# A change to a kernel

A Trainium2 kernel in raw Bass. Each change is traced through the code before it is run; then its result is given, and at the end why.

## The inputs

From the reference program:

~~~python
D_MODEL = 1024
BATCH = 1
SEQ = 512
DEPTH = 1
N_META = 16
GRID_W = 64
MLA_HEADS = 8
MLA_NOPE = 64
MLA_ROPE = 32
MLA_V = 64
MLA_QK = MLA_NOPE + MLA_ROPE
Q_LORA = 384
KV_LORA = 256
NA_HEADS = 8
NA_HEAD_DIM = 64
NA_MAX_ROWS = 8
NA_KW = 16
D_FF = 2816
Q_BLOCK = 128
ROPE_THETA = 10000.0
EPS = 1e-6
MLA_WIDTH = MLA_HEADS * MLA_V
NA_WIDTH = NA_HEADS * NA_HEAD_DIM
IN_SPLITS = (Q_LORA, KV_LORA, MLA_ROPE, NA_WIDTH, NA_WIDTH, NA_WIDTH, D_MODEL, D_MODEL)
IN_WIDTH = Q_LORA + KV_LORA + MLA_ROPE + 3 * NA_WIDTH + 2 * D_MODEL
kernel_name = 'hybrid_mla_natten_macaron_block'
_drawn_inputs = setup_inputs
def setup_inputs(seed: int = 0) -> dict:
    key = jax.random.key(seed)
    ks = jax.random.split(key, 24)
    def dense(k, shape, fan_in):
        return jax.random.normal(k, shape, jnp.float32) * fan_in ** -0.5
    def gain(k, shape):
        return 1.0 + 0.02 * jax.random.normal(k, shape, jnp.float32)
    L = DEPTH
    return {
        'x': jax.random.normal(ks[0], (BATCH, SEQ, D_MODEL), jnp.float32),
        'meta_tokens': jax.random.normal(ks[1], (N_META, D_MODEL), jnp.float32),
        'ffn1_norm': gain(ks[2], (L, D_MODEL)),
        'ffn1_w_gate': dense(ks[3], (L, D_MODEL, D_FF), D_MODEL),
        'ffn1_w_up': dense(ks[4], (L, D_MODEL, D_FF), D_MODEL),
        'ffn1_w_down': dense(ks[5], (L, D_FF, D_MODEL), D_FF),
        'mix_norm': gain(ks[6], (L, D_MODEL)),
        'w_in': dense(ks[7], (L, D_MODEL, IN_WIDTH), D_MODEL),
        'mla_q_a_norm': gain(ks[8], (L, Q_LORA)),
        'mla_w_uq': dense(ks[9], (L, Q_LORA, MLA_HEADS * MLA_QK), Q_LORA),
        'mla_kv_a_norm': gain(ks[10], (L, KV_LORA)),
        'mla_w_ukv': dense(ks[11], (L, KV_LORA, MLA_HEADS * (MLA_NOPE + MLA_V)), KV_LORA),
        'mla_q_head_norm': gain(ks[12], (L, MLA_QK)),
        'mla_k_head_norm': gain(ks[13], (L, MLA_QK)),
        'na_q_head_norm': gain(ks[14], (L, NA_HEAD_DIM)),
        'na_k_head_norm': gain(ks[15], (L, NA_HEAD_DIM)),
        'na_rel_bias': 0.02 * jax.random.normal(ks[16], (L, NA_HEADS, 2 * NA_MAX_ROWS - 1, 2 * NA_KW - 1), jnp.float32),
        'w_branch_a': dense(ks[17], (L, MLA_WIDTH, D_MODEL), MLA_WIDTH),
        'w_branch_b': dense(ks[18], (L, NA_WIDTH, D_MODEL), NA_WIDTH),
        'w_out': dense(ks[19], (L, D_MODEL, D_MODEL), D_MODEL),
        'ffn2_norm': gain(ks[20], (L, D_MODEL)),
        'ffn2_w_gate': dense(ks[21], (L, D_MODEL, D_FF), D_MODEL),
        'ffn2_w_up': dense(ks[22], (L, D_MODEL, D_FF), D_MODEL),
        'ffn2_w_down': dense(ks[23], (L, D_FF, D_MODEL), D_FF),
    }
def setup_inputs(seed=0):
    import zlib
    import numpy as np
    out = dict(_drawn_inputs(seed))
    spreads = {}
    factors = {'ffn1_norm': 6.468,
     'mix_norm': 8.0,
     'mla_q_a_norm': 8.0,
     'mla_kv_a_norm': 8.0,
     'mla_q_head_norm': 8.0,
     'mla_k_head_norm': 8.0,
     'na_q_head_norm': 8.0,
     'na_k_head_norm': 8.0,
     'na_rel_bias': 60.853,
     'ffn2_norm': 20.24}
    for name, (base, spread) in spreads.items():
        noise = np.random.default_rng([zlib.crc32(name.encode()), seed]).standard_normal(out[name].shape)
        drawn = base * np.exp(spread * noise) if base else spread * noise
        out[name] = __import__('jax').numpy.asarray(drawn.astype(out[name].dtype))
    for name, factor in factors.items():
        out[name] = (out[name] * factor).astype(out[name].dtype)
    return out
~~~

## The kernel

This version passes the check below. Parts that the changes do not touch are left out, as marked.

~~~python
from contextlib import ExitStack
import numpy as np
import concourse.bass as bass
from concourse import mybir
F32 = mybir.dt.float32
F32R = mybir.dt.float32r
BF16 = mybir.dt.bfloat16
ALU = mybir.AluOpType
ACT = mybir.ActivationFunctionType
AX = mybir.AxisListType
P = 128
D = 1024
DK = D // P
SEQ = 512
META = 16
T = SEQ + META
HALF = T // 2
FF = 2816
FC = FF // P
EPS = 1e-6
CONSTS = 5
PIECE = 1024
SLOTS = 3
HEADS = 8
PAIRS = HEADS // 2
QK = 96
NOPE = 64
ROPE = 32
HD = 64
QL = 384 // P
KL = 256 // P
ROWS = 8
BLK = 16
NEG = -1e30
G_FFN1, G_MIX, G_FFN2, G_QA, G_KVA, G_NAQ, G_NAK, G_MQ, G_MK = 0, 8, 16, 24, 27, 29, 30, 31, 32
C_FFN1 = 0
C_LAT = C_FFN1 + 3 * FC
C_NA = C_LAT + 6
UP_W = KL * P + QL * 2 * P
NA_FIRST = ("q:0:2 S0 q:2:5 S1 q:5:8 .q S2 .vs T0 k:0:3 S3 T1 k:3:6 S4 T2 k:6:8 .k S5 T3 S6 T4 S7 PV0 T5 st .st S8 T6 "
            "v:0:5 .na S9 v:5:8 .v T7 .nb vt .vt g0:0:8 .g0")
NA_STEP = ("T8p q:0:5 S0 T9p q:5:8 .q S1 PVp k:0:4 S2 .vs T0 k:4:8 .k S3 T1 g0:0:5 S4 T2 g0:5:8 .g0 S5 T3 g1:0:5 S6 T4 "
           "g1:5:8 .g1 S7 PV0 T5 st .st S8 T6 v:0:5 .na S9 v:5:8 .v T7 .nb vt .vt g2:0:8 .g2")
M_FIRST = ("S0 .u S1 k0 .k0 S2 T0 q0 .q0 S3 .vs T1 z0 .z0 .t0 S4 .s T2 .a0 S5 T3 k1 .k1 .b0 S6 T4 q1 .q1 S7 z1 PV0 "
           ".z1 .t1 T5 S8 g0:0:3 T6 .a1 S9 g0:3:8 T7 .g0 .b1")
M_STEP = ("g0:0:3 T8p g0:3:8 .g0 S0 T9p g1:0:3 S1 .u g1:3:8 .g1 PVp S2 T0 k0 .k0 S3 .vs T1 q0 .q0 S4 .s T2 z0 .z0 .t0 S5 T3 "
# ... lines 47 to 58 stand in the diff
PARTS = {n: DK for n in ("v", "q", "k", "g0", "g1", "g2")}
STREAM = [n for order in (NA_FIRST, NA_STEP, NA_STEP, NA_LAST, M_FIRST, M_STEP, M_STEP, M_LAST)
          for n in (x.split(":")[0] for x in order.split() if x == "V0" or x.split(":")[1:2] == ["0"])]
C_STEPS = C_NA + 3
C_V = C_STEPS + STREAM.index("V0")
C_BRANCH = C_STEPS + len(STREAM)
C_OUT = C_BRANCH + DK
C_FFN2 = C_OUT + DK
# ... lines 67 to 73 stand in the diff
        work = [[(n, int(lo or 0), int(hi or 1)) for n, lo, hi in ((x + "::").split(":")[:3] for x in o.split())]
                for o in (first, step, last, DRAIN)]
        self.work = [work[0], work[1], work[1], work[2], work[3]]
        self.jobs = [[n for n, lo, hi in w if hi == PARTS.get(n, 1) or (lo, hi) == (0, 1) and n not in PARTS]
                     for w in self.work]
        self.jobs = [[n for n in names if n[0] != "."] for names in self.jobs]
        self.pieces = [[n for n in names if n in PARTS or n == "V0"] for names in self.jobs]
    def _count(self, start, i, names, name):
        here = [n for n in self.jobs[i if isinstance(i, int) else 1] if n in names]
        at = here.index(name) if name in here else len([n for n in here if n in names])
        if isinstance(i, int):
            return start + sum(n in names for step in self.jobs[:i] for n in step) + at
        per = sum(n in names for n in self.jobs[1])
        return start + sum(n in names for n in self.jobs[0]) - per + at + per * i
    def job(self, name, i):
        return self._count(self.j, i, {n for w in self.jobs for n in w}, name) + 1
    def job_before(self, name, i):
        tails = [w[w.index(name):] for w in self.jobs[:2]]
        assert isinstance(i, int) or len(tails[0]) == len(tails[1])
        return self.job(name, i - 1)
    def prior(self, name, i):
        p = psum_pair(name)
        return self._count(self.b[p], i, {n for w in self.jobs for n in w if psum_pair(n) == p}, name)
    def _place(self, start, i, steps, name):
        if isinstance(i, int):
            return start + sum(map(len, steps[:i])) + steps[i].index(name), 0
        return start + len(steps[0]) - len(steps[1]) + steps[1].index(name), len(steps[1])
    def piece(self, name, i):
        c, per = self._place(self.c, i, self.pieces, name)
        assert per % SLOTS == 0
        return c, per // SLOTS * i if per else 0
    def gate(self, name, i):
        g, per = self._place(self.g, i, [[n for n in w if n[0] == "g"] for w in self.pieces], name)
        return g + per * i if per else g
    def at(self, name, i):
        return psum_pair(name), self.job(name, i), self.prior(name, i)
    def after(self):
        every = [n for w in self.jobs for n in w]
        return ([self.b[p] + sum(psum_pair(n) == p for n in every) for p in range(4)], self.j + len(every),
                self.c + sum(map(len, self.pieces)), self.g + sum(n[0] == "g" for n in every))
def ds(start, n=1):
    return slice(start, start + n) if isinstance(start, int) else bass.ds(start, n)
def at_start(i):
    return isinstance(i, int) and i == 0
def block_at(x):
    return (0, META) if x == 0 else (META + P * (x - 1), P)
class Own:
    def __init__(self, eng, semaphore):
        self.eng, self.semaphore = eng, semaphore
        self.base = self.n = self.per = self.i = 0
    def after(self, instruction):
        instruction.then_inc(self.semaphore, 1)
        self.n += 1
        self.eng.wait_ge(self.semaphore, self.base + self.n + (self.per * self.i if self.per else 0))
    def enter(self, per, i):
        self.base, self.n, self.per, self.i = self.base + self.n, 0, per, i
    def leave(self, steps):
        assert self.n == self.per, (self.n, self.per)
        self.base, self.n, self.per = self.base + self.per * steps, 0, 0
def build(nc, weights, up_weights, xT, gains, mats, rope, mask, bias, gates, out):
    n_pieces = weights.shape[0]
    assert n_pieces == N_PIECES
    with ExitStack() as ctx:
        def sb(name, shape, dt=F32):
            return ctx.enter_context(nc.sbuf_tensor(name, shape, dt))
        def sem(name):
            return ctx.enter_context(nc.semaphore(name))
        TILE = 4 * T
        place = [nc.sbuf_base + -nc.sbuf_base % 32]
        def take(size):
            place[0] += size
            return place[0] - size
        def at(name, byte, shape, dt=F32):
            return nc.alloc_sbuf_tensor_at(name, shape, dt, offset=byte)
        h = at("h", take(8 * TILE), [P, DK, T])
        x_hi = at("x_hi", take(8 * TILE), [P, DK, T], F32R)
        x_lo = at("x_lo", take(8 * TILE), [P, DK, T], F32R)
        w_raw = at("w_raw", take(4 * SLOTS * PIECE), [P, SLOTS, PIECE])
        w_hi = at("w_hi", take(4 * SLOTS * PIECE), [P, SLOTS, PIECE], F32R)
        w_lo = at("w_lo", take(4 * SLOTS * PIECE), [P, SLOTS, PIECE], F32R)
# ... lines 154 to 228 left out
        free = [sem(f"psum_free{p}") for p in range(4)]
# ... lines 230 to 239 left out
        small_turn = sem("small_turn")
# ... lines 241 to 260 left out
        gate_stored = sem("gate_stored")
# ... lines 262 to 305 left out
        def pe_norm_sums(v, p, prior):
            wait(nc.tensor, free[p], prior)
# ... lines 308 to 317 left out
        def dve_norm(v, p, prior, g0):
            nc.vector.wait_ge(free[p], prior + 1)
            nc.vector.reciprocal(rstd[:], rms[:]).then_inc(rstd_ready, 1)
            nc.vector.wait_ge(rstd_ready, v + 1)
            for m in range(DK + 1):
                if m < DK:
                    wait(nc.vector, x_split, DK * v + m - 1)
                    nc.vector.scalar_tensor_tensor(xs[:, m % 2, :], h[:, m, :], gain[:, g0 + m:g0 + m + 1],
# ... lines 326 to 370 left out
        def act_ffn(c, b, j, f):
            def gate(i):
                nc.scalar.wait_ge(jobs, up_job(j, 0, i))
                if not (isinstance(i, int) and i == 0):
                    nc.scalar.wait_ge(free[1], up_prior(b, 1, i - 1) + 1)
                nc.scalar.activation(two(silu[:]), pair(0), ACT.Silu).then_inc(free[0], 1)
# ... lines 377 to 381 left out
            def step(i):
                split_hi(c + 1, i, down_tile_job(j, DK - 1, i - 1) if not (isinstance(i, int) and i == 1)
                         else up_job(j, 1, 0))
                gate(i)
# ... lines 386 to 389 left out
            gate(0)
# ... lines 391 to 427 left out
        def pe_latents(j, b):
# ... lines 429 to 437 left out
            for p, tiles, (last, prior) in ((2, range(QL), (3, b[3] + 1)), (3, range(QL, QL + KL), (1, b[1] + 2))):
                nc.tensor.wait_ge(free[last], prior)
# ... lines 440 to 479 left out
        def pe_na_part(name, lo, hi, at, c, i):
            p, _, prior = at
            if lo == 0:
                nc.tensor.wait_ge(free[p], prior)
                if name in PARTS:
                    nc.tensor.wait_ge(lo_done, c + 1 + 3 * i)
                elif name == "vt":
                    nc.tensor.sem_inc(small_turn, 1)
            if name == "vt":
# ... lines 489 to 494 left out
            if name == "st":
# ... lines 496 to 508 left out
        def act_na_part(name, at, c, i, n, buffers_read):
            p, job, _ = at
            nc.scalar.wait_ge(jobs, job)
            if name == "vt":
# ... lines 513 to 519 left out
            elif name == "st":
# ... lines 521 to 558 left out
        def act_gate(name, plan, i, buffer):
            (p, job, _), (c, k), g = plan.at(name, i), plan.piece(name, i), plan.gate(name, i)
            nc.scalar.wait_ge(jobs, job)
            wait(nc.scalar, gate_stored, 16 * g)
            nc.scalar.activation(two(buffer[:]), pair(p), ACT.Copy).then_inc(free[p], 1)
            split_hi(c + 3, k, job)
            nc.scalar.wait_ge(free[p], plan.prior(name, i) + 1)
            nc.scalar.dma_start(gates[ds(g)].rearrange("a p t -> (a p) t"), buffer[:]).then_inc(gate_stored, 16)
        def pe_m_part(name, at, n):
            p, _, prior = at
            kind, e = name[0], int(name[1])
            nc.tensor.wait_ge(free[p], prior)
            if name == "V0":
# ... lines 572 to 599 left out
        def act_m_part(name, at, n, buffers_read):
# ... lines 601 to 603 left out
            if name == "V0":
# ... lines 605 to 609 left out
            elif name == "V2":
# ... lines 611 to 632 left out
            nc.vector.tensor_tensor(x[rows, :], x[rows, :], rstd[rows, :], ALU.add).then_inc(done, 1)
        def dve_m_turn(at, n, e, shared):
            nc.vector.wait_ge(free[at[0]], at[2] + 1)
            if shared:
                nc.vector.wait_ge(m_key_normed, 2 * n + e)
            dve_turn(m_q[:, e, :], m_done)
            nc.vector.wait_ge(m_done, 2 * n + e + 1)
        def pool_key(n, e):
            nc.gpsimd.wait_ge(rms_read, 2 + 2 * PAIRS + 2 * (2 * n + e + 1))
            nc.gpsimd.tensor_tensor(m_k[0:QK, e, :], m_k[0:QK, e, :], rstd[0:QK, :], ALU.mult).then_inc(m_key_normed, 1)
        def act_up_hi(n):
            nc.scalar.wait_ge(up_loaded, 16 * (n + 1))
            nc.scalar.activation(up_hi[:], up_raw[:], ACT.Copy).then_inc(up_hi_done, 1)
        def dve_up_lo(n):
            nc.vector.wait_ge(up_hi_done, n + 1)
            nc.vector.tensor_tensor(up_lo[:], up_raw[:], up_hi[:], ALU.subtract).then_inc(up_split, 1)
        def pool_up_load(n, job):
            if not at_start(n):
                nc.gpsimd.wait_ge(jobs, job)
            nc.gpsimd.dma_start(up_raw[:], up_weights[n]).then_inc(up_loaded, 16)
        BEGIN = ("q", "k", "v", "st", "vt")
        def begin_at(j, b, name):
            k = BEGIN.index(name)
            return k % 4, j + 1 + k, b[k % 4] + k // 4
        def pe_begin(j, b):
            for k, name in enumerate(BEGIN):
                if name == "st":
                    nc.tensor.wait_ge(free[1], b[1] + 1)
                if name == "vt":
                    nc.tensor.wait_ge(free[2], b[2] + 1)
                pe_na_part(name, 0, PARTS.get(name, 1), begin_at(j, b, name), C_NA + k, 0)
        def act_begin(j, b):
            for k, name in enumerate(BEGIN):
                act_na_part(name, begin_at(j, b, name), C_NA + k, 0, 0, None)
                if name == "q":
                    for t in range(QL + KL):
                        nc.scalar.wait_ge(lat_normed, QL if t < QL else QL + KL)
                        nc.scalar.activation(lat_hi[:, t, :], lat[:, t, :], ACT.Copy).then_inc(lat_hi_done, 1)
        def act_rotary_squares(j_stat):
            nc.scalar.wait_ge(jobs, j_stat)
            nc.scalar.activation(sq[NOPE:QK, 0, :], rot_sq[NOPE:QK, :], ACT.Copy)
        def dve_begin(j, b):
            split_lo(C_NA + 3, 0)
            for t in range(QL + KL):
                nc.vector.wait_ge(lat_hi_done, t + 1)
                nc.vector.tensor_tensor(lat_lo[:, t, :], lat[:, t, :], lat_hi[:, t, :],
                                        ALU.subtract).then_inc(lat_split, 1)
            for k in (1, 2):
                split_lo(C_NA + 3 + k, 0)
            for second in (False, True):
                dve_na_key(begin_at(j, b, "st"), 0, second)
            dve_turn(rot_k, rot_ready)
            nc.vector.wait_ge(rot_ready, 1)
        class Sync:
            def __init__(self, name):
                self.q_hi, self.q_lo = sem(f"{name}_split_hi"), sem(f"{name}_split_lo")
                self.bias = sem(f"{name}_exp_bias")
                self.exp = sem(f"{name}_exp")
                self.prob = sem(f"{name}_prob")
                self.p_hi = sem(f"{name}_p_hi")
                self.scale = sem(f"{name}_scale")
        na_sync, m_sync = Sync("na"), Sync("mla")
        def steps(eng, body):
            body(0)
            with eng.Fori(1, PAIRS - 1) as i:
                body(i)
            body(PAIRS - 1)
        def pair_of(i):
            return i if isinstance(i, int) else 1
        def na_width(x):
            a, e = NA_KEYS[x]
            return META + P * (e - a)
        def splits_per_step(mla):
            return 5 if mla else 3
        def scores_at(mla, x, p):
            return pair(p)[0:block_at(x)[1]] if mla else ps[0:block_at(x)[1], 2 * p, 0:na_width(x)]
        def prob_at(mla, u, x):
            n = block_at(x)[1]
            return two(prob[0:n, PROB[u], :]) if mla else prob[0:n, PROB[u], 0:na_width(x)]
        def pe_attention(mla, y, plan):
# ... lines 713 to 719 stand in the diff
                elif u == 0:
                    nc.tensor.wait_ge(y.q_lo, 2 + 3 * i)
                if x == 0:
                    nc.tensor.sem_inc(small_turn, 1)
                qh, ql, kh, kl = m_s if mla else na_s
                rows = slice(0, QK) if mla else slice(HD * e, HD * e + HD)
                if mla:
                    parts = [(pair(p)[0:n, a, :], a * HALF, HALF) for a in range(2)]
                else:
                    a, z = NA_KEYS[x]
                    parts = [(ps[0:n, 2 * p, 0:META], 0, META)]
                    if x:
                        parts.append((ps[0:n, 2 * p, META:na_width(x)], META + P * a, P * (z - a)))
                for dst, k0, w in parts:
                    for k, (l, r) in enumerate(((qh, kh), (qh, kl), (ql, kh))):
                        mm = nc.tensor.matmul(dst, l[rows, q0:q0 + n], r[rows, k0:k0 + w], start=k == 0, stop=k == 2)
                mm.then_inc(jobs, 1)
            def transposes(name, i, step):
                u = int(name[1])
                x = u % 5
                n, p = block_at(x)[1], T_PAIR
                nc.tensor.wait_ge(y.prob, UNITS * step + u + 1)
                wait(nc.tensor, free[p], plan.prior(name, i))
                if x == 0:
                    nc.tensor.sem_inc(small_turn, 1)
                a, z = (0, 4) if mla else NA_KEYS[x]
                src = prob[0:n, PROB[u], :]
                for k in range(z - a):
                    nc.tensor.transpose(ps[:, 2 * p, P * k:P * k + n], src[:, META + P * k:META + P * (k + 1)],
                                        mat[0:n, 0, 0:n])
                nc.tensor.transpose(ps[0:META, 2 * p + 1, 0:n], src[:, 0:META], mat[0:n, 0, 0:n]).then_inc(jobs, 1)
            def values(name, i, step):
                e = 1 if name == "PVp" else 0
                last = "T9p" if e else "T4"
                nc.tensor.wait_ge(free[psum_pair(last)], plan.prior(last, i) + 1)
                wait(nc.tensor, free[1], plan.prior(name, i))
                if not e:
                    nc.tensor.wait_ge(y.q_lo, splits_per_step(mla) * i + 3)
                m = P if e else HD
                if mla:
                    groups = [(2, 0, 272, [(a, 0, 272) for a in range(5)]),
                              (3, 272, 256, [(a, 272, 256) for a in range(5)])]
                else:
                    groups = [(2, META, SEQ, [(0, META, SEQ)] + [
                        (1 + a, META + P * lo, P * (hi - lo)) for a, (lo, hi) in enumerate(NA_KEYS[1:])]),
                        (3, 0, META, [(0, 0, META)])]
                for bank, base, _, parts in groups:
                    for k, (a, q0, w) in enumerate(parts):
                        rows = slice(0, META if a == 0 else P)
                        hi, lo = (pm_hi[:].unsqueeze(1), pm_lo[:].unsqueeze(1)) if a == 0 else (p_hi, p_lo)
                        for t, (l, r) in enumerate(((v_hi, hi), (v_hi, lo), (v_lo, hi))):
                            mm = nc.tensor.matmul(ps[0:m, bank, q0 - base:q0 - base + w], l[rows, a, 0:m],
                                                  r[rows, max(a - 1, 0), q0:q0 + w], start=k == 0 and t == 0,
                                                  stop=k == len(parts) - 1 and t == 2)
                mm.then_inc(jobs, 1)
            def step(i):
                for name, lo, hi in plan.work[pair_of(i)]:
                    before = i - 1 if name[-1] == "p" else i
                    if name[0] == ".":
                        continue
                    if name[0] == "S":
                        scores(int(name[1]), i)
                    elif name[0] == "T":
                        transposes(name, i, before)
# ... lines 784 to 789 stand in the diff
            steps(nc.tensor, step)
            for name in ("T8p", "T9p"):
                transposes(name, PAIRS, PAIRS - 1)
            values("PVp", PAIRS, PAIRS - 1)
        def split_q_k(mla, e):
            if mla:
                return [(x[0:QK, e, :], m_s[k][0:QK, :], m_s[k + 1][0:QK, :]) for k, x in ((0, m_q), (2, m_k))]
            return [(x[:], na_s[k][:], na_s[k + 1][:]) for k, x in ((0, na_q), (2, na_k))]
        def next_free(mla, y, name, i):
            if not mla:
                return y.q_lo, 3 * i + 2
            return y.q_lo, 5 * i + (5 if name[-1] == "1" else 2)
        def act_attention(mla, y, plan):
            def split(e, i):
                if e:
                    nc.scalar.wait_ge(jobs, plan.job("S4", i))
                elif not at_start(i):
                    nc.scalar.wait_ge(jobs, plan.job_before("S9", i))
                if mla:
                    nc.scalar.wait_ge(m_key_normed, 2 * i + e + 1)
                    nc.scalar.wait_ge(m_done, 2 * i + e + 1)
                else:
                    nc.scalar.wait_ge(na_k_ready, i + 1)
                for src, hi, _ in split_q_k(mla, e):
                    nc.scalar.activation(hi, src, ACT.Copy).then_inc(y.q_hi, 1)
# ... lines 815 to 821 stand in the diff
                    nc.scalar.activation(prob_at(mla, u, x), scores_at(mla, x, p), ACT.Exp,
                                         bias=exp_bias[0:n, u:u + 1], scale=q_scale[0:n, x, e:e + 1],
                                         accum_out=exp_sum[0:n, u:u + 1]).then_inc(free[p], 1)
                else:
                    nc.scalar.activation(prob_at(mla, u, x), prob_at(mla, u, x), ACT.Exp, bias=neg_max[0:n, u:u + 1],
                                         accum_out=exp_sum[0:n, u:u + 1]).then_inc(y.exp, 1)
            def hi_of_transposed(name, i, step):
                u = int(name[1])
                x = u % 5
                (q0, n), p = block_at(x), T_PAIR
                nc.scalar.wait_ge(jobs, plan.job(name, i))
                a, z = (0, 4) if mla else NA_KEYS[x]
                if z > a:
                    nc.scalar.activation(p_hi[:, a:z, q0:q0 + n], blocks(p, z - a, n), ACT.Copy)
                nc.scalar.activation(pm_hi[:, q0:q0 + n], ps[0:META, 2 * p + 1, 0:n],
                                     ACT.Copy).then_inc(y.p_hi, 1)
            def output(name, i, pair_no):
                e = 1 if name == "PVp" else 0
                rows = slice(HD * e, HD * e + HD)
                nc.scalar.wait_ge(jobs, plan.job(name, i))
                t = pair_no + 4 if mla else pair_no
                cuts = ((2, 0, 272), (3, 272, 256)) if mla else ((2, META, SEQ), (3, 0, META))
                for k, (bank, q0, w) in enumerate(cuts):
                    ins = nc.scalar.activation(o[rows, ds(t), q0:q0 + w].rearrange("p a t -> p (a t)"),
                                               ps[rows, bank, 0:w], ACT.Copy)
                ins.then_inc(free[1], 1)
            def step(i):
                split(0, i)
                if not mla and isinstance(i, int) and i == PAIRS - 1:
                    nc.scalar.wait_ge(rot_ready, 1)
                    act_rotary_squares(plan.job("st", PAIRS - 2))
# ... lines 853 to 859 stand in the diff
                        if not at_start(i):
                            nc.scalar.wait_ge(jobs, plan.job("PVp", i))
                        nc.scalar.activation(v_hi[:], val[:, :, ds(P * i, P)], ACT.Copy).then_inc(y.q_hi, 1)
                    elif name == ".s":
                        split(1, i)
                    elif name == ".u":
                        act_up_hi(i + 1)
                    elif name[0:2] in (".a", ".b", ".n", ".t"):
                        continue
                    elif name[:2] == ".g":
                        last = isinstance(i, int) and i == PAIRS - 1
                        act_gate(name[1:], plan, i, gate_m if mla and not last else gate_na)
                    elif name in (".q", ".k", ".st", ".v", ".vt"):
                        act_na_part(name[1:], plan.at(name[1:], i),
                                    *(plan.piece(name[1:], i) if name[1:] in PARTS else (0, 0)), i + 1,
                                    next_free(mla, y, name, i))
                    elif name[0] == ".":
                        act_m_part(name[1:], plan.at(name[1:], i), i + 1 if mla else 0, next_free(mla, y, name, i))
                    elif name[0] == "S":
                        exp(int(name[1]), i)
                    elif name[0] == "T":
                        hi_of_transposed(name, i, before)
                    elif name[:2] == "PV":
                        output(name, i, before)
            steps(nc.scalar, step)
            hi_of_transposed("T8p", PAIRS, PAIRS - 1)
            hi_of_transposed("T9p", PAIRS, PAIRS - 1)
            output("PVp", PAIRS, PAIRS - 1)
        def prob_free(eng, plan, u, i):
            user = PROB_USER[u]
            if user in ("T6", "T7"):
                if not at_start(i):
                    eng.wait_ge(jobs, plan.job_before(user, i))
            elif user[-1] != "p" or not at_start(i):
                eng.wait_ge(jobs, plan.job(user, i))
        def blocks(p, count, n):
            return ps[:, 2 * p, 0:P * count].rearrange("p (k q) -> p k q", q=P)[:, :, 0:n]
        def dve_attention(mla, y, plan):
            def split(e, i):
                first = splits_per_step(mla) * i + 3 * e
                for k, (src, hi, lo) in enumerate(split_q_k(mla, e)):
                    nc.vector.wait_ge(y.q_hi, first + k + 1)
                    nc.vector.tensor_tensor(lo, src, hi, ALU.subtract).then_inc(y.q_lo, 1)
# ... lines 903 to 909 stand in the diff
                                                      negate=True))
                    nc.vector.tensor_tensor(exp_bias[0:n, u:u + 1], neg_max[0:n, u:u + 1],
                                            q_scale[0:n, x, e:e + 1], ALU.mult).then_inc(y.bias, 1)
                    return
                prob_free(nc.vector, plan, u, i)
                w = na_width(x)
                if x == 0:
                    nc.vector.tensor_scalar(prob[0:n, PROB[u], 0:w], ps[0:n, 2 * p, 0:w], q_scale[0:n, x, e:e + 1],
                                            None, ALU.mult).then_inc(free[p], 1)
                else:
                    if x == 1:
                        nc.vector.wait_ge(bias_ready, 3 * (2 * i + e) + 3)
                    at_bias = (0, 0, META + 2 * P, META + 2 * P, 2 * META + 5 * P)[x]
                    nc.vector.scalar_tensor_tensor(prob[:, PROB[u], 0:w], ps[:, 2 * p, 0:w], q_scale[:, x, e:e + 1],
                                                   na_bias[:, e, at_bias:at_bias + w], ALU.mult,
                                                   ALU.add).then_inc(free[p], 1)
                nc.vector.wait_ge(free[p], plan.prior(f"S{u}", i) + 1)
                nc.vector.tensor_reduce(neg_max[0:n, u:u + 1], prob[0:n, PROB[u], 0:w], AX.X, ALU.max,
                                        negate=True).then_inc(y.bias, 1)
            def normalise(u, i):
# ... lines 930 to 936 stand in the diff
                w = T if mla else na_width(x)
                nc.vector.tensor_scalar(prob[0:n, PROB[u], 0:w], prob[0:n, PROB[u], 0:w], exp_rec[0:n, u:u + 1], None,
                                        ALU.mult).then_inc(y.prob, 1)
            def lo_of_transposed(name, i, step):
                u = int(name[1])
                x = u % 5
                (q0, n), p = block_at(x), T_PAIR
                nc.vector.wait_ge(y.p_hi, UNITS * step + u + 1)
                a, z = (0, 4) if mla else NA_KEYS[x]
                if z > a:
                    nc.vector.tensor_tensor(p_lo[:, a:z, q0:q0 + n], blocks(p, z - a, n),
                                            p_hi[:, a:z, q0:q0 + n], ALU.subtract)
                nc.vector.tensor_tensor(pm_lo[:, q0:q0 + n], ps[0:META, 2 * p + 1, 0:n],
                                        pm_hi[:, q0:q0 + n], ALU.subtract).then_inc(free[p], 1)
            def in_order(work):
                order, later = [], []
                for name, _, _ in work:
                    if name[0] == "." and (name[1:] in PARTS or name == ".V2"):
                        later.append(name)
                        continue
                    order.append(name)
                    if name[0] == "S":
                        order, later = order + later, []
                return order + later
            def step(i):
                if not at_start(i):
                    normalise(9, i - 1)
                nc.vector.reciprocal(q_scale[:], q_rms[:]).then_inc(y.scale, 1)
                nc.vector.wait_ge(y.scale, i + 1)
                split(0, i)
                if not mla and isinstance(i, int) and i == PAIRS - 1:
                    dve_up_lo(0)
                for name in in_order(plan.work[pair_of(i)]):
                    before = i - 1 if name[-1] == "p" else i
                    if name[0] == "S":
                        u = int(name[1])
                        top(u, i)
                        if u > 0:
                            normalise(u - 1, i)
                    elif name == ".u":
                        dve_up_lo(i + 1)
                    elif name == ".vs" and not mla:
                        nc.vector.wait_ge(y.q_hi, splits_per_step(mla) * i + 3)
                        nc.vector.tensor_tensor(v_lo[:], val[:, :, ds(P * i, P)], v_hi[:],
                                                ALU.subtract).then_inc(y.q_lo, 1)
                    elif name == ".vs":
                        continue
                    elif name == ".s":
                        nc.vector.wait_ge(y.q_lo, 5 * i + 3)
                        split(1, i)
                    elif name in (".na", ".nb"):
                        dve_na_key(plan.at("st", i), i + 1, name == ".nb")
                    elif name[:2] == ".g":
                        split_lo(*ahead(plan.piece(name[1:], i)))
                    elif name[:2] in (".a", ".b"):
                        dve_m_key(plan.at("z" + name[2], i), i + 1 if mla else 0, int(name[2]), name[1] == "b", mla)
                    elif name in (".q", ".k", ".st", ".v", ".vt"):
                        if name[1:] in PARTS:
                            split_lo(*ahead(plan.piece(name[1:], i)))
                    elif name[0:2] == ".t":
                        dve_m_turn(plan.at("q" + name[2], i), i + 1 if mla else 0, int(name[2]), mla)
                    elif name == ".V2":
                        split_lo(C_V + SLOTS, 0)
                    elif name[0] == ".":
                        continue
                    elif name[0] == "T":
                        lo_of_transposed(name, i, before)
                    elif name[:2] == "PV":
                        continue
            per = 2 * UNITS + 4 if mla else UNITS
            dve.enter(per - 1, 0)
            step(0)
            dve.leave(1)
            with nc.vector.Fori(1, PAIRS - 1) as i:
                dve.enter(per, i - 1)
                step(i)
            dve.leave(PAIRS - 2)
            step(PAIRS - 1)
            normalise(9, PAIRS - 1)
            lo_of_transposed("T8p", PAIRS, PAIRS - 1)
            lo_of_transposed("T9p", PAIRS, PAIRS - 1)
        def pool_attention(y, plan):
            def step(i):
                if not isinstance(i, int):
                    pool_up_load(i + 1, plan.job_before("q1", i))
                for name, _, _ in plan.work[pair_of(i)]:
                    if name == ".vs":
# ... lines 1024 to 1073 left out
        def pool_gate_load(j_sq, j_prob):
            for m in range(DK):
                nc.gpsimd.wait_ge(gate_stored, 32 * (m + 1))
# ... lines 1077 to 1140 left out
        m_plan = Plan(*(na_plan.after()[k] for k in (1, 0, 2, 3)), M_FIRST, M_STEP, M_LAST)
# ... lines 1142 to 1231 left out
        def _(gp):
# ... lines 1233 to 1240 left out
            pool_gate_load(m_plan.job("z1", PAIRS - 2), m_plan.job("T7", PAIRS - 1))
# ... lines 1242 to 1248 left out
def ffn_pieces(gate, up, down):
    g, u, d = column_pieces(gate), column_pieces(up), down.reshape(FC, P, D)
# ... lines 1251 to 1261 left out
def mixer_pieces(a):
# ... lines 1263 to 1271 left out
    gate = np.stack([column_pieces(gates[:, :D]), column_pieces(gates[:, D:])], 1).reshape(-1, P, PIECE)
    queue = {"q": iter(q), "k": iter(k), "v": iter(v), "g": iter(gate), "V": iter(values)}
# ... lines 1274 to 1311 left out
def kernel(**inputs):
# ... lines 1313 to 1317 left out
    ffn1, ffn2 = (ffn_pieces(*(a[f"ffn{n}_w_{k}"][0] for k in ("gate", "up", "down"))) for n in (1, 2))
# ... lines 1319 to 1332 left out
    gates = nc.dram_tensor("gates", (2 * DK, P, T), F32, kind="Internal").ap()
# ... lines 1334 to 1338 left out
~~~

## The check

Each version is built for the chip and then run in the instruction-level simulator with its race detector on. The run must end, and the outputs must be finite and agree with the reference within bounds. A version can fail by a data race, a semaphore race, a deadlock, NaN or inf, wrong values, a read of memory that it has not written, or a refusal by the build. The simulator fills memory that was never written with NaN and refuses most reads of bytes that still belong to an earlier tile.

## Change 1, to the kernel above

~~~diff
--- before.py
+++ after.py
@@ -47,12 +47,11 @@
           ".a0 k1 .k1 S6 T4 .b0 q1 .q1 S7 z1 PV0 .z1 .t1 T5 S8 g2:0:3 T6 .a1 S9 g2:3:8 T7 .g2 .b1")
 NA_LAST = ("T8p S0 T9p S1 PVp k0 .k0 S2 T0 q0 .q0 S3 .vs T1 z0 .z0 .t0 S4 T2 .a0 V0 .V0 S5 T3 .b0 V1 .V1 S6 T4 V2 .V2 "
            "S7 PV0 k1 .k1 T5 S8 q1 .q1 T6 S9 T7 z1 .z1 .t1 .a1 .b1")
-M_LAST = ("g0:0:3 T8p g0:3:8 .g0 S0 T9p g1:0:1 S1 g1:1:2 PVp S2 T0 g1:2:3 S3 .vs T1 g1:3:4 S4 .s T2 g1:4:5 S5 T3 g1:5:6 S6 T4 "
-          "g1:6:7 S7 PV0 T5 g1:7:8 .g1 S8 T6 S9 T7")
+M_LAST = ("g1:0:3 T8p g1:3:8 .g1 S0 T9p g0:0:1 S1 PVp S2 T0 g0:1:2 S3 .vs T1 g0:2:3 S4 .s T2 g0:3:4 S5 T3 g0:4:5 S6 T4 "
+          "g0:5:6 S7 PV0 T5 g0:6:7 S8 T6 g0:7:8 .g0 S9 T7")
 DRAIN = "T8p T9p PVp"
-S_PAIR = {"S0": 0, "S1": 1, "S2": 0, "PVp": 1, "S3": 0, "S4": 1, "S5": 0, "S6": 1, "S7": 0, "PV0": 1,
-          "S8": 0, "S9": 1}
-T_PAIR, FILL_PAIR = 2, 3
+S_PAIR, T_PAIR = 0, 2
+ODD_PAIR = {n: 1 for n in ("PV0", "PVp", "k", "g1", "v", "g2", "k0", "k1", "V0", "V2")}
 UNITS = 10
 PROB = (0, 1, 2, 0, 1, 2, 0, 1, 2, 3)
 PROB_USER = ("T6", "T7", "T8p", "T0", "T1", "T2", "T3", "T4", "T5", "T9p")
@@ -67,7 +66,7 @@
 N_PIECES = C_FFN2 + 3 * FC
 NA_KEYS = ((0, 0), (0, 2), (0, 3), (1, 4), (2, 4))
 def psum_pair(name):
-    return S_PAIR[name] if name in S_PAIR else T_PAIR if name[0] == "T" else FILL_PAIR
+    return S_PAIR if name[0] == "S" else T_PAIR if name[0] == "T" else ODD_PAIR.get(name, 3)
 class Plan:
     def __init__(self, j, b, c, g, first, step, last):
         self.j, self.b, self.c, self.g = j, b, c, g
@@ -713,7 +712,7 @@
             def scores(u, i):
                 e, x = divmod(u, 5)
                 q0, n = block_at(x)
-                p = S_PAIR[f"S{u}"]
+                p = S_PAIR
                 wait(nc.tensor, free[p], plan.prior(f"S{u}", i))
                 if mla and x == 0:
                     nc.tensor.wait_ge(y.q_lo, 2 + 3 * e + 5 * i)
@@ -784,6 +783,10 @@
                     elif name[:2] == "PV":
                         values(name, i, before)
                     elif name in PARTS or name in ("st", "vt"):
+                        if name in ("st", "vt"):
+                            of = plan.at("k" if name == "st" else "v", i)
+                            nc.tensor.wait_ge(free[of[0]], of[2] + 1)
+                            nc.tensor.sem_inc(small_turn, 1)
                         pe_na_part(name, lo, hi, plan.at(name, i), *(plan.piece(name, i) if name in PARTS else (0, 0)))
                     else:
                         pe_m_part(name, plan.at(name, i), i + 1 if mla else 0)
@@ -815,7 +818,7 @@
             def exp(u, i):
                 e, x = divmod(u, 5)
                 n = block_at(x)[1]
-                p = S_PAIR[f"S{u}"]
+                p = S_PAIR
                 nc.scalar.wait_ge(y.bias, UNITS * i + u + 1)
                 if mla:
                     prob_free(nc.scalar, plan, u, i)
@@ -853,7 +856,7 @@
                     nc.scalar.wait_ge(gate_stored, 16 * plan.gate("g2", PAIRS - 2) + 16)
                     act_up_hi(0)
                 if mla and isinstance(i, int) and i == PAIRS - 1:
-                    nc.scalar.wait_ge(gate_stored, 16 * plan.gate("g0", i))
+                    nc.scalar.wait_ge(gate_stored, 16 * plan.gate("g1", i))
                 for name, lo, hi in plan.work[pair_of(i)]:
                     before = i - 1 if name[-1] == "p" else i
                     if name == ".vs":
@@ -903,7 +906,7 @@
             def top(u, i):
                 e, x = divmod(u, 5)
                 n = block_at(x)[1]
-                p = S_PAIR[f"S{u}"]
+                p = S_PAIR
                 nc.vector.wait_ge(jobs, plan.job(f"S{u}", i))
                 if mla:
                     dve.after(nc.vector.tensor_reduce(neg_max[0:n, u:u + 1], scores_at(mla, x, p), AX.XY, ALU.max,
@@ -930,7 +933,7 @@
                 x = u % 5
                 n = block_at(x)[1]
                 if mla:
-                    nc.vector.wait_ge(free[S_PAIR[f"S{u}"]], plan.prior(f"S{u}", i) + 1)
+                    nc.vector.wait_ge(free[S_PAIR], plan.prior(f"S{u}", i) + 1)
                 else:
                     nc.vector.wait_ge(y.exp, UNITS * i + u + 1)
                 dve.after(nc.vector.reciprocal(exp_rec[0:n, u:u + 1], exp_sum[0:n, u:u + 1]))
~~~

### Trace

1. The hunks in order.
- `M_LAST`: g1 now runs first as parts 0:3 and 3:8. g0 is spread as eight single parts from T9p to T7.
- `S_PAIR`, `ODD_PAIR`, `psum_pair`: all S jobs use pair 0 and T keeps pair 2. PV, k, g1, v, g2, k0, k1, V0 and V2 use pair 1. The rest (q, st, vt, g0, q0, q1, z0, z1, V1) uses pair 3.
- `scores`, `exp`, `top`, `normalise`: `p` and the `free` index become 0.
- PE `step`: st and vt gain a wait on the release of k or v, and a `small_turn` increment.
- ACT `step`: the wait before the last MLA step names g1.

2. Does the split of g0 still make one job and one piece? `self.jobs` takes a PARTS name when `hi == 8`. The list has `g1:3:8` and then 0:1, 1:2, 2:3, 3:4, 4:5, 5:6, 6:7, 7:8 of g0. Each part appears once. `STREAM` takes the starts, `g1:0:3` then `g0:0:1`; `pieces` takes completions, g1 then g0. The orders agree, so weight slots agree. In `mixer_pieces` the queue key "g" feeds `iter(gate)` positionally, and `gate()` indexes positionally, so the last two DRAM gates are still slots 14 and 15 by order. The numeral in the name carries no meaning there. The ACT wait `16 * plan.gate("g1", i)` equals the old value, because g1 is now the first of the step.

3. Can two jobs of one pair be open together? `prior` counts by completion, so a same-pair job between a start and its end would give a wrong prior and overwrite banks.
- NA_FIRST: q (3) closes after S2 has not yet come; k (1) spans S3, T1, S4, T2, S5, T3, S6-free ground and closes before PV0; v (1) spans only S9.
- NA_STEP: k opens after PVp. g0 (3) spans S4, T2. g1 (1) spans S6, T4 and closes before PV0. v opens after PV0.
- M_STEP: g1 (1) spans only S1 and closes before PVp; g2 opens after PV0.
- M_LAST: g0 (3) spans PVp and PV0, which are pair 1, and S and T in pairs 0 and 2. g1 closes before PVp.

The swap in `M_LAST` is what keeps this true. Correction for NA_FIRST: k closes at `k:6:8`, right after T2; it is q that spans S0 and S1. No same-pair overlap either way.

4. Counts for a looped step. `_count` with a register gives start + count(step 0) − per + at + per·i. For S: step 0 has 10, per is 10, so S4 at i=1 has prior start + 14, and at i=2 start + 24. `normalise(9, i - 1)` at i=1 gives start + 10 − 10 + 9 = start + 9, wait value start + 10: the release of S9 in step 0. For i=3 the integer branch gives start + 30 for S0. For pair 1 in NA: step 0 holds k, PV0, v = 3; step 1 holds PVp, k, g1, PV0, v, g2 = 6. PVp at i=1 gives start + 3 − 6 + 0 + 6 = start + 3, right. At i=2 start + 9, right.

5. With a single S pair, S(u+1) waits for S(u) to be consumed. Is there a cycle? In MLA the consumer is `exp(u)` on ACT, needing `y.bias` from `top(u)` and, by `prob_free`, job T(u−3) for u from 3 to 8 (for the other u a T job on the scores of the step before). PE issues T0 before S3 and T5 before S8, so the job is earlier than S(u) itself. T(u−3) needs `normalise(u-3)`, which DVE does after `top(u-2)`; that needs job S(u−2), already issued. In NA the consumer is `top(u)` on DVE, with the same T jobs. ACT items ahead of `exp(u)` follow PE items ahead of S(u). No cycle closes.

6. Does ACT's or DVE's order block at the moved `.g0`? PE: S8, T6, g0:7:8, S9. ACT: exp 8, T6, `.g0`, exp 9. DVE's `in_order` puts `.g0` after S9, so `top(9)` and `normalise(8)` come first; S9 on PE waits only for exp(8), not for the split. `act_gate` needs job g0 and the earlier DMA store, both free to finish. It closes.

7. What ordering did the single filler pair give that is now gone? st reads squares of q and k. Its pair-3 prior in step 0 is q, which is before k, so that prior alone does not order k's ACT work. The added `nc.tensor.wait_ge(free[of[0]], of[2] + 1)` covers k: `of[2]` is k's prior and +1 its release. vt transposes what `.v` writes, and its own prior is st; the same wait with v covers it. In `pe_begin` the same two waits stand on the pairs of k and v.

8. z0 and z1 have no new wait. z0's pair-3 prior is the release of q0. ACT handles `.k0` before `.q0`, and the Trainium skill's PSUM page states that the ScalarE queue is strict FIFO. Is that completion? `hi_of_transposed` puts one increment on the second of two activations and DVE then reads both, so the passing code relies on this ACT order in the checker. The same holds for k1, q1, z1. The bodies of `pe_m_part` and `act_m_part` are left out; their calls receive the pair through `at`.

9. Could a later filler overwrite operands still being read? k1 no longer waits for z0's release. `.k1` on ACT acts after job k1, and PE matmuls complete in order, so z0's matmul has read its squares. For V0 in NA_LAST writing `val` while DVE's `.vs` reads it: PE's T2 waits for T1's release, which DVE gives after `.vs`, and V0 follows T2. That T chain is unaltered.

10. PV0 and PVp write banks 2 and 3, pair 1, matching `ODD_PAIR`. k in NA_STEP opens after PVp and waits for `output`'s increment on `free[1]`. g1 before PV0 releases through ACT `.g1`, ahead of ACT's PV0. Each pair is serial, so each `free` value belongs to one job even though ACT and DVE both increment. No two engines meet in a bank.

11. `small_turn` gets extra increments from PE. Every printed use is an increment by PE; no printed line waits on it. Its declaration is printed, and the change does not touch it. `FILL_PAIR` has no remaining printed use. Operands and tile shapes do not alter, so space and legality stay as they were.

12. Forecast: the pair map, counts and piece order agree. The new access looked at most closely is st reading k's squares once k and q use different pairs; the added wait on k's release covers it. The remaining doubt lies in left-out filler bodies that might rely on a single pair, chiefly the z jobs. A pass is expected.

Verdict before the run: it passes the check (chance of passing: 85 in 100).

### Result

The version passed the check.

## Why change 1 passed

A near version deadlocked:

~~~text
DeadlockException: Deadlock detected!
simulate(): machine quiescent with 18 timeline(s) still parked — deadlock:
  core 0 I-3413: parked on SemWait { wait: SyncWait { sync_type: semaphore, id: 116, ant_name: Some("psum_free1"), wait_mode: sem_ge_imm, wait_value: Some(86), wait_reg: None }, receive_overhead_ns: 12 }
  core 0 I-6249: parked on SemWait { wait: SyncWait { sync_type: semaphore, id: 166, ant_name: Some("mla_exp_bias"), wait_mode: sem_ge_imm, wait_value: Some(32), wait_reg: None }, receive_overhead_ns: 4 }
[cut]
~~~

From that version to this one:

~~~diff
--- before.py
+++ after.py
@@ -48,6 +48,6 @@
 NA_LAST = ("T8p S0 T9p S1 PVp k0 .k0 S2 T0 q0 .q0 S3 .vs T1 z0 .z0 .t0 S4 T2 .a0 V0 .V0 S5 T3 .b0 V1 .V1 S6 T4 V2 .V2 "
            "S7 PV0 k1 .k1 T5 S8 q1 .q1 T6 S9 T7 z1 .z1 .t1 .a1 .b1")
-M_LAST = ("g0:0:3 T8p g0:3:8 .g0 S0 T9p g1:0:1 S1 g1:1:2 PVp S2 T0 g1:2:3 S3 .vs T1 g1:3:4 S4 .s T2 g1:4:5 S5 T3 g1:5:6 S6 T4 "
-          "g1:6:7 S7 PV0 T5 g1:7:8 .g1 S8 T6 S9 T7")
+M_LAST = ("g1:0:3 T8p g1:3:8 .g1 S0 T9p g0:0:1 S1 PVp S2 T0 g0:1:2 S3 .vs T1 g0:2:3 S4 .s T2 g0:3:4 S5 T3 g0:4:5 S6 T4 "
+          "g0:5:6 S7 PV0 T5 g0:6:7 S8 T6 g0:7:8 .g0 S9 T7")
 DRAIN = "T8p T9p PVp"
 S_PAIR, T_PAIR = 0, 2
@@ -857,5 +857,5 @@
                     act_up_hi(0)
                 if mla and isinstance(i, int) and i == PAIRS - 1:
-                    nc.scalar.wait_ge(gate_stored, 16 * plan.gate("g0", i))
+                    nc.scalar.wait_ge(gate_stored, 16 * plan.gate("g1", i))
                 for name, lo, hi in plan.work[pair_of(i)]:
                     before = i - 1 if name[-1] == "p" else i
~~~

The easiest break is a filler left open in `M_LAST` across another job of its own PSUM pair. `_count` ranks a name by its completed part, but `pe_na_part` waits `free[p]` for that prior at `lo == 0`. `psum_pair` now puts PVp, PV0 and g1 on pair 1.

The near version kept `g1:0:1` ahead of `PVp` and finished with `g1:7:8` after `PV0`. The prior of g1 therefore counts the releases of both, while PE issues both only after that wait. PE can never go on.

The message fits: `psum_free1` is awaited at 86, likely by PE at `g1:0:1`. `mla_exp_bias` at 32 is `UNITS * i + u + 1` with i=3, u=1. That is the exponential of S1, the next score job, which was never issued.

The passing order closes g1 before S0 and spreads g0, on pair 3. No other pair 3 job stands in `M_LAST`, so its prior is already met by earlier steps. Before change 1 the same g1 spread was safe, because fillers had `FILL_PAIR` and PVp and PV0 had pair 1. The rule comes from the code.

On a chip. No chip run of this version is shown, and a pass in the simulator leaves that open.

The trace in hindsight. The forecast was right. Step 3 decided it: it walked the split fillers of `M_LAST` against the other jobs of their pairs and saw that the swap keeps them apart.

Step 3 is false on the consequence, "would give a wrong prior and overwrite banks". The prior would be two releases beyond what can have happened, and PE would hang. It is also false that k "spans S3, T1, S4, T2, S5, T3": `k:6:8` precedes S5, which the step's own correction mostly repairs.

Steps 8 and 9 leaned on left-out bodies of `pe_m_part` and `act_m_part`. The pass settles those doubts for the simulator only.

To carry over. When PSUM pairs are reassigned and a job is issued in parts, check that no other job of its pair completes between its first and last part. If the prior is counted at completion but awaited at the first part, such a job makes the engine wait for its own later work.
